# A change to a kernel

A Trainium2 kernel in raw Bass. Each change is traced through the code before it is run; then its result is given, and at the end why.

## The inputs

From the reference program:

~~~python
D_MODEL = 1024
BATCH = 1
SEQ = 256
DEPTH = 2
HEAD_DIM = 64
N_RET = 6
N_NSA = 6
N_KV = 2
HPG = N_NSA // N_KV
N_GM = 4
GM_DIM = 64
RET_W = N_RET * HEAD_DIM
NSA_W = N_NSA * HEAD_DIM
GM_W = N_GM * GM_DIM
MIX_W = RET_W + NSA_W + GM_W
RET_CHUNK = 128
CMP_LEN = 32
CMP_STRIDE = 16
SEL_BLOCK = 64
N_SEL = 16
WINDOW = 512
Q_BLOCK = 128
GM_CHUNK = 128
N_BUCKETS = 32
MAX_DISTANCE = 128
ROPE_THETA = 10000.0
D_FF = -(-8 * D_MODEL // (3 * 256)) * 256
SPLIT_SIZES = (RET_W, RET_W, RET_W, RET_W, NSA_W, 3 * 2 * N_KV * HEAD_DIM, 3 * N_NSA, 2 * GM_W)
IN_W = sum(SPLIT_SIZES)
EPS = 1e-6
BIG = 1e9
NEG = -1e30
DEPTH_2 = 1
D_MIX = D_MODEL
GLA_WIDTH = D_MIX // 2
S5_WIDTH = D_MIX - GLA_WIDTH
GLA_HEADS = 4
GLA_DV = GLA_WIDTH // GLA_HEADS
GLA_DK = GLA_DV // 2
GLA_LOWRANK = 16
GLA_TAU = 16.0
GLA_CHUNK = 64
S5_CH = 16
S5_GROUPS = S5_WIDTH // S5_CH
S5_STATE = 64
DT_MIN = 1e-3
DT_MAX = 1e-1
N_EXPERTS = 32
TOP_K = 4
D_FF_2 = D_MODEL
SWIGLU_ALPHA = 1.702
SWIGLU_LIMIT = 7.0
def setup_inputs(seed=0):
    out = dict(first_inputs(seed))
    for name, value in second_inputs(seed + 1).items():
        if name != "x":
            out[name + "_2"] = value
    return out
def setup_inputs(seed=0):
    import zlib
    import numpy as np
    out = dict(_drawn_inputs(seed))
    spreads = {}
    factors = {'nsa_q_gain': 8.0,
     'nsa_k_gain': 8.0,
     'gm_b': 3.543,
     'mix_post_g_2': 3.163,
     'ffn_post_g_2': 4.708,
     'b_alpha_2': 2.954,
     'gla_norm_g_2': 3.2,
     's5_lambda_re_2': 200.0,
     's5_lambda_im_2': 2.74,
     's5_log_dt_2': 2.872,
     's5_b_re_2': 13.504,
     's5_b_im_2': 10.036,
     's5_c_re_2': 3.508,
     's5_c_im_2': 3.536,
     's5_glu_b_2': 8.0,
     'router_b_2': 4.303,
     'exp_b_gu_2': 8.0,
     'exp_b_down_2': 8.0}
    for name, (base, spread) in spreads.items():
        noise = np.random.default_rng([zlib.crc32(name.encode()), seed]).standard_normal(out[name].shape)
        drawn = base * np.exp(spread * noise) if base else spread * noise
        out[name] = __import__('jax').numpy.asarray(drawn.astype(out[name].dtype))
    for name, factor in factors.items():
        out[name] = (out[name] * factor).astype(out[name].dtype)
    return out
~~~

## The kernel

This version passes the check below. Parts that the changes do not touch are left out, as marked.

~~~python
from contextlib import ExitStack
import numpy as np
import concourse.bass as bass
from concourse import mybir
F32 = mybir.dt.float32
I32 = mybir.dt.int32
U32 = mybir.dt.uint32
ALU = mybir.AluOpType
ACT = mybir.ActivationFunctionType
AX_X = mybir.AxisListType.X
P = 128
T, TT = 256, 2
D, KC = 1024, 8
DEPTH = 2
# ... lines 15 to 17 left out
HD, NH = 64, 6
# ... lines 19 to 32 left out
NCMP = 15
WIN_BUCKETS = 32
PC_ATTN, PC_FFN, PC_QG, PC_KG, PC_GB, PC_PE, PC_WS, PC_W2 = 0, 8, 16, 17, 20, 24, 56, 568
PC_N = 568 + 128
K_ID, K_GAIN, K_FLIP, K_COS, K_SIN, K_DEC, K_TRI = 0, 128, 136, 264, 328, 392, 392 + 6 * 256
# ... lines 38 to 42 left out
K_ALL = K_EM + 128
# ... lines 44 to 50 left out
Q_GG = 802 + 1024
Q_N = Q_GG + 2
ENDS_AT = 64
DT, MAG, ANG, SIN_, COS_, T1, T2, ABR, ABI, FRE, FIM, GLB = (slice(16 * i, 16 * i + 16) for i in range(12))
# ... lines 55 to 103 left out
    def to(self, ins, sem, value):
        ins.then_inc(sem, 1)
        self.eng.wait_ge(sem, value)
# ... lines 107 to 110 left out
        assert self.n == self.steps, ("links in the loop", self.n, self.steps)
        self.base, self.n = self.start + trips * self.steps, 0
def attention_loads():
    return [("win", n) for n in range(5)] + [("cw1", 0)] + [("win", n) for n in range(5, WIN_BLOCKS)] + [("wout", n) for n in range(2)]
# ... lines 115 to 121 stand in the diff
    DOWN_ORDER += [(_j, which) for which in (FIRST, SECOND, SIXTH, FIFTH, FOURTH, THIRD, SEVENTH)]
DOWN_ORDER += [(DN_SLOTS - 2, which) for which in (FIRST, SECOND, SIXTH, FIFTH, THIRD)]
DOWN_ORDER += [(DN_SLOTS - 1, which) for which in (FIRST, SIXTH, SECOND, FIFTH, THIRD)]
DOWN_ORDER += [(_j, which) for which in (SEVENTH, FOURTH) for _j in (DN_SLOTS - 2, DN_SLOTS - 1)]
# ... lines 126 to 128 left out
def first_plan():
    blocks = [("gu", i) for i in range(FF_BLOCKS)] + [("dn", j) for j in range(DN_SLOTS)]
    due = [(max(0.0, k - LAYER_RING + 1.0), key) for k, key in enumerate(blocks) if k >= 2]
    for h in range(HALVES):
        over = next(b for b in range(len(CHUNKS)) if sum(CHUNKS[:b + 1]) >= 4 * (h - 1)) if h >= 2 else -1.0
        due.append((over + 0.7, ("ada", h)))
    return blocks[:2] + [("params", 0)] + [key for _, key in sorted(due, key=lambda one: one[0])]
def last_plan():
    keys = [("gu", 0), ("gu", 1), ("params", 1)] + [("gu", i) for i in range(2, FF_BLOCKS)] + [("dn", j) for j in range(DN_SLOTS)]
# ... lines 138 to 158 left out
PLACE, LOADS_BEFORE = place_loads()
USES_BEFORE = [n + (0, 0, 1, 1, 2, 2)[s] for s, n in enumerate(LOADS_BEFORE)]
SUMS_BEFORE = USES_BEFORE[3] + 2
def counts_before(steps):
    at, out = 0, {}
    for name, n in steps:
        out[name] = at
        at += n
    return out
# ... lines 168 to 171 left out
def slot_done(l, j):
    return max(down_done(l, j, which) for which in DOWN_BANK)
def sums_of(l, j):
# ... lines 175 to 181 stand in the diff
    ("n_hd_1", 4), ("u_ed", 1), ("al_d", 1), ("al_b", 1), ("al_q", 1), ("sc_d", 2), ("st_d", 1), ("go_d", 2), ("s5_d", 1), ("w_x2_0", 2), ("w_x2_1", 2), ("w_h1", 1),
    ("m_ch", 1), ("m_top", 1), ("m_gd", 1), ("m_cnt", 1), ("m_tab", 1), ("r_done", 2)])
def program(nc, a, out, scratch):
    ctx = ExitStack()
    with ctx:
# ... lines 187 to 190 left out
        mega = sb("mega", [P, 4096 * RING + TT * D + TT * IN_W])
        ring = mega[:, 0:4096 * RING].rearrange("p (s n) -> p s n", s=RING)
        x = sb("x", [P, TT, D])
        xn = mega[:, 4096 * RING:4096 * RING + TT * D].rearrange("p (t d) -> p t d", t=TT)
# ... lines 195 to 200 left out
        tenth = sb("tenth", [P, 4096])
        par = sb("par", [P, PC_N])
        bm = sb("bm", [P, NH, T])
        K = sb("K", [P, K_ALL])
        tmp = sb("tmp", [P, 1536])
        st = sb("st", [P, 256])
# ... lines 207 to 217 left out
        S = [ws[:, 2048 + 384 * i:2432 + 384 * i] for i in range(4)]
# ... lines 219 to 228 left out
        ident = K[:, K_ID:K_ID + P]
        bm_rows = bm[:, :, :].rearrange("p h t -> p (h t)")
        pf = proj[:, :, :].rearrange("p t c -> p (t c)")
        blf = late[:, 13 * T:13 * T + 4 * NCMP * 16]
# ... lines 233 to 240 left out
        tsums = ((pf[:, 3072:3584], pf[:, 3584:4096], blf[:, 0:512], pf[:, 5924:6436]),
                 (K[:, K_DEC:K_DEC + 512], K[:, K_DEC + 512:K_DEC + 1024], tmp[:, 512:1024], tmp[:, 1024:1536]))
        tsums = [[m.rearrange("p (k t) -> p k t", k=4) for m in each] for each in tsums]
        wsums = [[area[:, 1024 * i:1024 * i + 1024] for i in range(3)] for area in (pf, ring[:, 4, :])]
# ... lines 245 to 251 stand in the diff
        def quarters(i, l):
            wt = ring[:, PLACE[("gu", i), l][0], :].rearrange("p (k n) -> p k n", k=KC)
            return [[wt[:, 4 * kh:4 * kh + 4, 256 * nh:256 * nh + 256] for nh in range(2)] for kh in range(2)]
        def down_rows(j, l):
            return pf[:, 0:2048] if (j, l) == (DN_SLOTS - 1, 1) else ring[:, PLACE[("dn", j), l][0], 0:min(4096, 1024 * (FF_TILES - 4 * j))]
# ... lines 257 to 259 left out
        def act_tiles(j, l, t, h):
            if j < DN_SLOTS - 1:
                return act_T[l][2 * j + h][:, 256 * t:256 * t + 256]
            return act_T[l][2 * j][:, 256 * t + P * h:256 * t + P * h + P]
        def act_sum(j, i):
            n = 256 if j < DN_SLOTS - 1 else P
# ... lines 266 to 276 left out
        g_row = pf[:, 2048:4096]
        gate_rows = tenth[:, 0:2048]
        p2 = pf[:, 4096:4096 + Q_N]
        g_ffn = K[:, K_DEC:K_DEC + 1024]
        junk = K[:, K_DEC + 1024:K_DEC + 1536]
# ... lines 282 to 288 left out
        la, lb = tTf[:, 2048:2560], tTf[:, 2560:3072]
        alr = tTf[0:16, 3072:3328]
        bmf = bm[:, :, :].rearrange("p h t -> p (h t)")
# ... lines 292 to 304 stand in the diff
        zt = [K[:, K_DEC:K_DEC + 1024].rearrange("p (a n) -> p a n", a=2), xn[:, :, 512:1024]]
        yq = tTf[:, 1024:2048]
        dtile = [t.rearrange("p (a n) -> p a n", a=2) if len(t.shape) == 2 else t for t in (bmf[:, 0:1024], xn[:, :, 0:512], xn[:, :, 0:512], ssm[:, 0:2, :])]
        gst = [K[:, K_DEC + 1024:K_DEC + 1280], K[:, K_DEC + 1280:K_DEC + 1536], tmp[:, 1024:1280]]
        glu_w = post.rearrange("p (k n) -> p k n", k=4)
        bgu = bmf[:, 1024:1536]
        mgs, mth = tmp[:, 512:1024], K[:, K_DEC + 1024:K_DEC + 1536]
# ... lines 312 to 318 left out
        xr = par[:, 0:512]
# ... lines 320 to 343 left out
        freed = [sem(f"freed{i}") for i in range(RING)]
# ... lines 345 to 361 left out
        def _(sp):
            sp.dma_start(x[:, 0, :], a["x"][0, 0:P, :]).then_inc(g.s_id, 16)
            for n, (key, l) in enumerate(LOADS):
                if key[0] == "params":
                    sp.wait_ge(g.s_wo, TT * (l + 1))
                    sp.dma_start(p2, a["params_2"]).then_inc(g.r_par, 16)
                    if l == 0:
                        sp.dma_start(c_in, a["c_row"].broadcast_to([P, D])).then_inc(g.r_row, 16)
                    else:
                        sp.dma_start(ssm.rearrange("p i n -> p (i n)"), a["ssm_matrices"]).then_inc(g.r_ssm, 16)
                        sp.dma_start(post, a["post_gains"].broadcast_to([P, 2048])).then_inc(g.r_row, 16)
# ... lines 373 to 379 left out
                if key[0] == "glu":
                    sp.wait_ge(g.p_v, len(DOWN_ORDER) * DEPTH)
                    sp.dma_start(post, a["s5_glu_w"]).then_inc(g.r_glu, 16)
                    continue
                if (key, l) not in PLACE:
                    sp.wait_ge(g.s_gd, 1)
# ... lines 386 to 388 left out
                sp.wait_ge(freed[slot], use + 1)
                src, width = source_2(key) if key[0] in ("ada", "win2", "wout2") else source(key, l)
                if n == 0:
                    sp.dma_start(ring[:, slot, 0:width // 2], src[:, 0:width // 2]).then_inc(g.r_ssm, 16)
                    sp.dma_start(x[:, 1, :], a["x"][0, P:2 * P, :]).then_inc(g.s_x, 16)
                    sp.dma_start(ring[:, slot, width // 2:width], src[:, width // 2:width]).then_inc(landed[slot], 16)
                    continue
                if n == LAYER_RING - 1:
                    sp.wait_ge(g.s_b0, 1)
                    sp.dma_start(scratch, brow).then_inc(g.s_b1, 16)
                    sp.dma_start(K[:, K_FLIP:K_ALL], a["constants"][:, K_FLIP:K_ALL]).then_inc(g.s_k, 16)
# ... lines 400 to 402 left out
                sp.dma_start(ring[:, slot, 0:width], src).then_inc(landed[slot], 16)
            for s in FIRST_ORDER:
                sp.wait_ge(freed[s], USES_BEFORE[s] + 1)
                sp.dma_start(slot_of(0, s), a["exp_w"][0, s]).then_inc(landed[s], 16)
            sp.wait_ge(landed[3], 16 * LOADS_BEFORE[3] + 16)
            sp.dma_start(slot_of(1, 3), a["exp_w"][1, 3]).then_inc(landed[3], 16)
            sp.wait_ge(g.pe2, PE2["gl_p"] + 1)
            sp.wait_ge(landed[0], 16 * LOADS_BEFORE[0] + 16)
            sp.dma_start(slot_of(1, 0), a["exp_w"][1, 0]).then_inc(landed[0], 16)
            sp.wait_ge(g.dve2, DVE2["s5_d"] + 1)
            sp.wait_ge(landed[2], 16 * LOADS_BEFORE[2] + 16)
# ... lines 414 to 417 left out
            sp.wait_ge(landed[1], 16 * LOADS_BEFORE[1] + 16)
# ... lines 419 to 422 left out
            for e in range(1, N_EXPERTS):
                before, done = done, items_until(e - 1)
                for s in range(4 if e == 1 else 0, RING):
                    last = (s + 2) % RING
                    sp.wait_ge(freed[last], (before if s < 4 else done) + (USES_BEFORE[last] + 1))
                    sp.wait_ge(landed[s], 16 * (e + LOADS_BEFORE[s]))
# ... lines 429 to 434 left out
        def _(act):
            link = Link(act, g.s_act)
            act.dma_start(K[:, 0:K_FLIP], a["constants"][:, 0:K_FLIP]).then_inc(g.s_id, 16)
# ... lines 438 to 441 left out
            def decay_rows(q):
                tile = dtile[q].rearrange("p a (b t) -> p a b t", b=2)
                mag = s5v[:, MAG][:, 4 * q:4 * q + 4].rearrange("p (a b) -> p a b", a=2).unsqueeze(3)
                link(nc.scalar.activation(tile, mag.broadcast_to([P, 2, 2, T]), ACT.Copy))
                link.to(nc.scalar.activation(tile[:, :, :, 0:1], mag, ACT.Copy, scale=0.0), g.u_de, q + 1)
            for l in range(DEPTH):
# ... lines 448 to 459 left out
                for t in range(TT):
                    act.wait_ge(g.s_xt, TT * l + t + 1)
                    turned(g.s_ha, TT * l, t, (K[:, K_GAIN:K_GAIN + 8], par[:, PC_ATTN:PC_ATTN + 8])[l])
                    if l == 0 and t == 0:
                        act.dma_start(par[:], a["layer_params"][0]).then_inc(g.s_par, 16)
# ... lines 465 to 467 left out
                def projected(b):
                    act.wait_ge(g.s_pj, l * 14 + 2 * b + 2)
                    act.sem_inc(freed[PLACE[("win", b), l][0]], 1)
# ... lines 471 to 482 left out
                def exps(p):
                    for i in range(2):
# ... lines 485 to 487 left out
                        link(nc.scalar.activation(s[:, 0:256], s[:, 0:256], ACT.Exp, scale=-1.0, bias=st[:, 64 + 2 * c + 1:64 + 2 * c + 2],
                                                  accum_out=st[:, 96 + 2 * c + 1:96 + 2 * c + 2]))
                        link.to(nc.scalar.activation(s[:, 256:384], s[:, 256:384], ACT.Exp, scale=-1.0, bias=st[:, 64 + 2 * c:64 + 2 * c + 1],
                                                     accum_out=st[:, 96 + 2 * c:96 + 2 * c + 1]), g.s_ex, l * 12 + c + 1)
# ... lines 492 to 554 left out
                if l + 1 < DEPTH:
                    act.dma_start(par[:], a["layer_params"][l + 1]).then_inc(g.s_par, 16)
# ... lines 557 to 564 left out
                def fast_block(i):
# ... lines 566 to 575 left out
                    act.sem_inc(freed[PLACE[("gu", i), l][0]], 1)
                    link.to(nc.scalar.activation(th_T[:, 256:512], gate_1, ACT.Tanh, scale=0.5), g.s_th, l * (2 * FF_BLOCKS - 1) + 2 * i + 1)
                if l == 0:
                    act.wait_ge(g.dve2, DVE2["c_row"] + 1)
                    link.to(nc.scalar.activation(PS[:, 6:8, :], c_row.rearrange("p (b n) -> p b n", b=2), ACT.Copy), g.act2, ACT2["c_ps"] + 1)
                else:
                    act.wait_ge(g.dve2, DVE2["u_ang"] + 1)
                    link(nc.scalar.activation(s5v[:, MAG], s5v[:, MAG], ACT.Exp))
                    link(nc.scalar.activation(s5v[:, SIN_], s5v[:, ANG], ACT.Sin))
                    link.to(nc.scalar.activation(s5v[:, COS_], s5v[:, ANG], ACT.Sin, scale=0.5), g.act2, ACT2["u_sin"] + 1)
# ... lines 586 to 588 left out
                    fast_block(i)
                def freed_down(j):
                    if (("dn", j), l) in PLACE:
                        act.wait_ge(g.p_v, slot_done(l, j))
# ... lines 593 to 601 stand in the diff
                    for j in range(DN_SLOTS - 2, DN_SLOTS):
                        freed_down(j)
            act.wait_ge(g.dve2, DVE2["x_add_0"] + 1)
            link.to(nc.scalar.activation(tTf[:, 0:1024], x[:, 0, :], ACT.Square, accum_out=st[:, 230:231]), g.act2, ACT2["n_sq"] + 1)
            act.wait_ge(g.p_v, down_done(1, DN_SLOTS - 2, SEVENTH))
            act.wait_ge(g.dve2, DVE2["n_y_0"] + 1)
# ... lines 608 to 615 stand in the diff
            act.wait_ge(g.pe2, PE2["n_t"] + 1)
# ... lines 617 to 622 stand in the diff
                    link(shifted(c, 0, 4 + c // 4, 0))
            act.wait_ge(g.pe2, PE2["n_t"] + 2)
            for c in range(4, KC):
                link.to(shifted(c, 1, 7, 0), g.act2, ACT2["n_hc"] + c - 3)
            decay_rows(1)
# ... lines 628 to 636 left out
            copied(alr, PS[0:16, 5, 0:256], g.act2, ACT2["al_e"] + 1)
# ... lines 638 to 714 left out
            act.sem_inc(freed[PLACE[("wout2", 0), 1][0]], 1)
            mixed_squares(1, 1)
            act.sem_inc(freed[PLACE[("wout2", 1), 1][0]], 1)
# ... lines 718 to 736 left out
            with act.Fori(0, items) as n:
# ... lines 738 to 744 left out
                act.sem_inc(freed[5], 1)
                nc.scalar.activation(ysb, PS[:, 2, :], ACT.Copy).then_inc(g.m_ye, 1)
            for t in range(TT):
# ... lines 748 to 751 left out
                nc.scalar.activation(tbf[:, 1024 * t:1024 * t + 1024].rearrange("p (b n) -> p b n", b=2), PS[:, 4 + 2 * t:6 + 2 * t, :], ACT.Square,
                                     accum_out=st[:, 230 + t:231 + t]).then_inc(g.m_fs, 1)
        @block.vector
        def _(v):
# ... lines 756 to 781 left out
            def chunk(n):
# ... lines 783 to 794 left out
                if c == 3:
                    v.sem_inc(freed[slot], 1)
# ... lines 797 to 810 left out
            def conditions():
                v.wait_ge(g.act2, ACT2["c_th"] + 1)
                link.to(v.scalar_tensor_tensor(c_row, c_junk, 1.0, c_in, ALU.add, ALU.mult), g.dve2, DVE2["c_row"] + 1)
            def angles():
                v.wait_ge(g.r_par, 32)
                v.wait_ge(g.act2, ACT2["u_dt"] + 1)
# ... lines 817 to 823 left out
            def cosines():
                v.wait_ge(g.act2, ACT2["u_sin"] + 1)
                link(v.tensor_tensor(s5v[:, COS_], s5v[:, COS_], s5v[:, COS_], ALU.mult))
                link.to(v.tensor_scalar(s5v[:, COS_], s5v[:, COS_], -2.0, 1.0, ALU.mult, ALU.add), g.dve2, DVE2["u_cs"] + 1)
            def state_matrices():
                link(v.tensor_tensor(s5v[:, ABR], s5v[:, MAG], s5v[:, COS_], ALU.mult))
                link(v.tensor_scalar(s5v[:, ABR], s5v[:, ABR], -1.0, None, ALU.add))
                link(v.tensor_tensor(s5v[:, ABI], s5v[:, MAG], s5v[:, SIN_], ALU.mult))
                lre, lim = p2[:, Q_LRE:Q_LRE + 16], p2[:, Q_LIM:Q_LIM + 16]
                link(v.tensor_tensor(s5v[:, T1], lre, lre, ALU.mult))
                link(v.tensor_tensor(s5v[:, T2], lim, lim, ALU.mult))
                link(v.tensor_tensor(s5v[:, T1], s5v[:, T1], s5v[:, T2], ALU.add))
                link(v.reciprocal(s5v[:, T1], s5v[:, T1]))
                link(v.tensor_tensor(s5v[:, FRE], s5v[:, ABR], lre, ALU.mult))
                link(v.tensor_tensor(s5v[:, T2], s5v[:, ABI], lim, ALU.mult))
                link(v.tensor_tensor(s5v[:, FRE], s5v[:, FRE], s5v[:, T2], ALU.add))
                link(v.tensor_tensor(s5v[:, FRE], s5v[:, FRE], s5v[:, T1], ALU.mult))
                link(v.tensor_tensor(s5v[:, FIM], s5v[:, ABI], lre, ALU.mult))
                link(v.tensor_tensor(s5v[:, T2], s5v[:, ABR], lim, ALU.mult))
# ... lines 843 to 868 stand in the diff
            for l in range(DEPTH):
                def turned(done, n, t, gain):
                    link.to(v.tensor_tensor(hT[:, 0:4, P * t:P * t + P], PS[:, 4 + 2 * t, :].rearrange("p (c m) -> p c m", c=4),
                                            gain[:, 0:4].unsqueeze(2).broadcast_to([P, 4, P]), ALU.mult), done, n + t + 1)
# ... lines 873 to 974 left out
                v.sem_inc(freed[PLACE[("cw1", 0), l][0]], 1)
# ... lines 976 to 1063 left out
                for t in range(TT):
                    aux = tmp[:, 0:384].rearrange("p (h d) -> p h d", d=HD)
# ... lines 1066 to 1068 left out
                for t in range(TT):
                    v.wait_ge(g.s_wo, TT * l + t + 1)
                    if t == 1:
                        v.sem_inc(freed[PLACE[("wout", 1), l][0]], 1)
                        v.sem_inc(freed[4], 1)
                        v.sem_inc(freed[5], 1)
# ... lines 1075 to 1133 left out
                def act_sums(j):
                    n = 4 * (DN_SLOTS * l + j)
                    a11, a12, a21, a22 = (act_tiles(j, l, t, h) for t in range(TT) for h in range(2))
                    s1, s2, s3, s4 = (act_sum(j, i) for i in range(4))
# ... lines 1138 to 1145 left out
                def first_block():
# ... lines 1147 to 1158 left out
                    else:
                        v.wait_ge(g.act2, ACT2["c_ps"] + 1)
                    v.wait_ge(g.s_gv, l + 1)
                    v.sem_inc(freed[PLACE[("gu", 0), l][0]], 1)
# ... lines 1163 to 1170 left out
                def fast_block(i):
# ... lines 1172 to 1194 left out
                    v.sem_inc(g.e_x, 1)
                    next_sums(i, (4,))
                    if i == FF_BLOCKS - 1:
# ... lines 1198 to 1205 stand in the diff
                        v.wait_ge(g.p_v, slot_done(l, j - 1))
                    act_sums(j + 1)
                    condition(FF_BLOCKS + j, 0, 1)
                    v.wait_ge(g.p_v, down_done(l, j, FIFTH))
                    down_sums(j + 1, (1, 2))
                    if j + 1 == DN_SLOTS - 1:
                        down_sums(j + 1, (3, 4))
                    condition(FF_BLOCKS + j, 1, 2)
                    if j + 1 < DN_SLOTS - 1:
                        down_sums(j + 1, (3,))
# ... lines 1216 to 1221 stand in the diff
                    def product(which):
                        v.wait_ge(g.p_v, down_done(l, DN_SLOTS - 1, which))
                        return PS[:, DOWN_BANK[which], :]
# ... lines 1225 to 1251 left out
            def first_scaled():
                v.wait_ge(g.act2, ACT2["n_sq"] + 1)
                link.to(scaled(0), g.dve2, DVE2["n_y_0"] + 1)
            summed_up(lambda t, ins: link.to(ins, g.dve2, DVE2[f"x_add_{t}"] + 1), first_scaled)
            v.wait_ge(g.act2, ACT2["n_sq1"] + 1)
            link(scaled(1))
            link.to(v.tensor_scalar(xn[:, 1, :], x[:, 1, :], st[:, 237:238], None, ALU.mult), g.dve2, DVE2["n_xn_1"] + 1)
            v.wait_ge(g.pe2, PE2["n_t"] + 2)
            for c in range(4):
                link.to(shifted(c, 1, 6, 0), g.dve2, DVE2["n_hd_1"] + c + 1)
            def rotated(q):
                er, ei = (etab[q][:, i, :].rearrange("p (a b t) -> p a b t", a=2, b=2) for i in range(2))
# ... lines 1264 to 1270 stand in the diff
                link(v.tensor_tensor(z2[q % 2].rearrange("p i (j t) -> p i j t", j=4),
                                     etab[q][:, 0, :].rearrange("p (j t) -> p j t", j=4).unsqueeze(1).broadcast_to([P, 2, 4, T]),
                                     PS[:, 0:4, :].rearrange("p j (i t) -> p i j t", i=2), ALU.mult))
                link(v.tensor_tensor(t0, ei, bi_, ALU.mult))
                link.to(v.tensor_tensor(t1, ei, br_, ALU.mult), g.u_bd, q + 1)
                link(v.tensor_tensor(zr, zr, t0, ALU.add))
                link(v.tensor_tensor(zi, zi, t1, ALU.subtract))
            def scanned(q):
                v.wait_ge(g.u_de, q + 1)
                n = 1024 if q in (0, 3) else 512
                rows = [bmf[:, 0:1024]] if q == 0 else [tbf[:, 0:1024]] if q == 3 else [xn[:, a, 0:512] for a in range(TT)]
# ... lines 1282 to 1309 left out
            v.wait_ge(g.act2, ACT2["al_l"] + 1)
# ... lines 1311 to 1314 left out
            v.wait_ge(g.act2, ACT2["al_ln"] + 1)
# ... lines 1316 to 1323 left out
            v.wait_ge(g.act2, ACT2["al_x"] + 1)
# ... lines 1325 to 1392 left out
            v.wait_ge(g.s_gd, 1)
# ... lines 1394 to 1471 left out
            with v.Fori(0, items) as n:
# ... lines 1473 to 1482 left out
                v.wait_ge(freed[3], n + SUMS_BEFORE)
# ... lines 1484 to 1507 left out
        def _(pe):
# ... lines 1509 to 1522 left out
            for s in range(LAYER_RING):
                pe.sem_inc(freed[s], 1)
# ... lines 1525 to 1530 left out
            for l in range(DEPTH):
# ... lines 1532 to 1538 left out
                def first_rows():
                    w0 = ring[:, PLACE[("win", 0), 0][0], 0:KC * WIDTH[0]].rearrange("p (k n) -> p k n", k=KC)
                    def part(t, ks):
# ... lines 1542 to 1553 left out
                    part(0, range(4, KC)).then_inc(g.s_pj, 1)
                    pe.wait_ge(g.s_hd, 2)
                    pe.wait_ge(g.s_ha, 2)
                    part(1, range(KC)).then_inc(g.s_pj, 1)
# ... lines 1558 to 1721 left out
                def mixed(t, tiles, nhs=(0, 1)):
                    for nh in nhs:
# ... lines 1724 to 1726 left out
                        if 2 in tiles and t == 1 and nh == 0:
                            ins.then_inc(freed[PLACE[("wout", 0), l][0]], 1)
# ... lines 1729 to 1797 left out
                for t in range(TT):
                    pe.wait_ge(g.s_mre, TT * l + t + 1)
                    mixed(t, (0, 1, 2)).then_inc(g.s_wo, 1)
# ... lines 1801 to 1804 left out
                def first_block():
                    wt = arrived(("gu", 0), l).rearrange("p (k n) -> p k n", k=KC)
                    for part in range(2):
# ... lines 1808 to 1818 left out
                        ins.then_inc((g.s_gu, g.s_gv)[part], 1)
# ... lines 1820 to 1824 left out
                def fast_block(i):
# ... lines 1826 to 1828 left out
                    s1, s2, s4 = sums_like(l, b11)
# ... lines 1830 to 1856 left out
                def down_product(j, which):
# ... lines 1858 to 1864 left out
                    s1, s2, s4 = down_sums_of(l, j)
                    def product(left, right):
# ... lines 1867 to 1869 left out
                        ins.then_inc(g.p_v, 1)
# ... lines 1871 to 1910 left out
            def rows(key, t, bank, ks):
                wt = landed_2(key)
                for k in ks:
                    ins = pe.matmul(PS[:, bank, :], hT[:, k, P * t:P * t + P], wt[:, k, :], start=k == 0, stop=k == KC - 1)
                return ins
# ... lines 1916 to 1920 left out
            def inputs(q):
# ... lines 1922 to 1924 left out
                for j in range(4):
                    part = slice(32 * j, 32 * j + 32)
# ... lines 1927 to 1929 left out
            def outputs(q):
# ... lines 1931 to 1933 left out
                srcs = (pp2[q % 2][:, 0, :], etab[q][:, 1, :], etab[q][:, 0, :], pp2[q % 2][:, 1, :])
# ... lines 1935 to 1939 left out
            def idle_products(n, bank):
                for _ in range(n):
                    pe.matmul(PS[:, bank, :], ident, K[:, K_ONE:K_ONE + 512], start=True, stop=True)
            pe.wait_ge(g.act2, ACT2["n_xa"] + 1)
# ... lines 1944 to 1953 stand in the diff
                pe.wait_ge(g.dve2, DVE2["n_hd_1"] + i + 1)
                pe.matmul(PS[:, 5, 0:256], w0[:, i, 0:P], hT[:, i, :], start=i == 0, stop=False)
# ... lines 1956 to 1962 stand in the diff
            columns(("win2", 0), 1, 6, 0).then_inc(g.u_p, 1)
            columns(("win2", 0), 2, 7, 0).then_inc(g.u_p, 1)
            inputs(1)
            columns(("win2", 0), 3, 6, 0).then_inc(g.u_p, 1)
            pe.wait_ge(g.u_p, 4)
            pe.sem_inc(freed[PLACE[("win2", 0), 1][0]], 1)
            wl = p2[:, Q_WL:Q_WL + 128].rearrange("p (k n) -> p k n", k=KC)
# ... lines 1970 to 1976 stand in the diff
            ins.then_inc(g.pe2, 1)
            rows(("win2", 2), 0, 4, (5, 6, 7)).then_inc(g.vo_p, 1)
            inputs(2)
            pe.wait_ge(g.vo_e, 1)
            for f in range(2):
                ins = columns(("win2", 1), f, 4, 256 * f)
            ins.then_inc(g.qk_p, 1)
            pe.wait_ge(g.dve2, DVE2["al_d"] + 1)
            for f in range(2):
                ins = columns(("win2", 1), 2 + f, 5, 256 * f)
            ins.then_inc(g.qk_p, 1)
            pe.wait_ge(g.qk_e, 1)
            pe.wait_ge(g.dve2, DVE2["u_cm"] + 1)
            outputs(0)
            pe.wait_ge(g.qk_p, 2)
            pe.sem_inc(freed[PLACE[("win2", 1), 1][0]], 1)
            inputs(3)
            rows(("win2", 2), 1, 6, range(KC)).then_inc(g.vo_p, 1)
# ... lines 1995 to 1997 left out
            pe.sem_inc(freed[PLACE[("win2", 2), 1][0]], 1)
            rows(("win2", 3), 0, 7, range(KC)).then_inc(g.vo_p, 1)
            outputs(2)
            pe.wait_ge(g.u_c, 2)
            pe.sem_inc(freed[3], 1)
# ... lines 2003 to 2015 left out
            pe.wait_ge(g.act2, ACT2["ke_e"] + 1)
# ... lines 2017 to 2022 left out
            rows(("win2", 3), 1, 6, range(KC)).then_inc(g.vo_p, 1)
            pe.wait_ge(g.vo_p, 4)
            pe.sem_inc(freed[PLACE[("win2", 3), 1][0]], 1)
# ... lines 2026 to 2033 left out
            for pair in range(2):
                for c in (1, 2, 3):
                    for h in (2 * pair, 2 * pair + 1):
                        half, part = slice(64 * (h % 2), 64 * (h % 2) + 64), slice(64 * (c % 2), 64 * (c % 2) + 64)
# ... lines 2038 to 2052 left out
            for s in (2, 4, 5):
                pe.sem_inc(freed[s], 1)
# ... lines 2055 to 2085 left out
            def logits(t):
                pe.matmul(PS[:, 2 + t, 256:288], lgT[:, t, :], K[:, K_I32:K_I32 + 32], start=True, stop=True).then_inc(g.pe2, 1)
# ... lines 2088 to 2092 left out
            pe.matmul(PS[:, 0, 0:32], ident, p2[:, Q_RB:Q_RB + 32], start=False, stop=True).then_inc(g.pe2, 1)
# ... lines 2094 to 2170 left out
            def item(n, r):
                pe.wait_ge(g.m_xge, n + 1)
                for s in range(3):
# ... lines 2174 to 2177 left out
                    ins.then_inc(freed[s], 1)
# ... lines 2179 to 2182 left out
                sums(r, 3, 1, 1).then_inc(freed[3], 1)
# ... lines 2184 to 2197 left out
                for c in range(KC):
# ... lines 2199 to 2205 left out
                    if c == 3:
                        ins.then_inc(freed[s], 1)
# ... lines 2208 to 2226 left out
        def _(pool):
            link = Link(pool, g.u_pl)
            pool.wait_ge(g.s_k, 16)
            for l in range(DEPTH):
# ... lines 2231 to 2233 left out
                cos, sin = (K[:, o:o + 64].rearrange("p (t f) -> p t f", t=TT).unsqueeze(2).broadcast_to([P, TT, 6, 32]) for o in (K_COS, K_SIN))
                aux = raux.rearrange("p (t h f) -> p t h f", t=TT, h=6)
                for i in range(2):
# ... lines 2237 to 2244 left out
                    link(pool.tensor_tensor(aux, src[:, :, :, 0, :], sin, ALU.mult))
                    link.to(pool.tensor_tensor(dst[:, :, :, 1, :], dst[:, :, :, 1, :], aux, ALU.add), g.s_rope, 2 * l + i + 1)
                if l == 0:
                    pool.wait_ge(g.s_wo, TT)
                    for u in range(1, FF_BLOCKS + 1):
                        key, m = ("gu", u) if u < FF_BLOCKS else ("dn", 0), sums_of(0, u - 1)
                        (b11, b12), (b21, b22) = quarters(u, 0) if u < FF_BLOCKS else down_quarters(0, 0)
                        s1, s2, s4 = sums_like(0, b11)
# ... lines 2253 to 2256 left out
                            pool.wait_ge(g.t_x, m)
                        link.to(pool.tensor_tensor(s1, b12, b11, ALU.subtract), g.t_w, m + 1)
                        link.to(pool.tensor_tensor(s2, b22, s1, ALU.subtract), g.t_w, m + 2)
# ... lines 2260 to 2286 stand in the diff
                    link(pool.tensor_tensor(b1, b0, cw, ALU.mult))
                    link(pool.tensor_tensor(aux, a0, sw, ALU.mult))
                    ins = pool.tensor_tensor(b1, b1, aux, ALU.add)
                    w *= 2
# ... lines 2291 to 2299 stand in the diff
                if i == 0:
# ... lines 2301 to 2311 stand in the diff
                pool.wait_ge(g.u_sc, q + 1)
                if q >= 2:
                    pool.wait_ge(g.u_c, q - 1)
                er, ei, zr = etab[q][:, 0, :], etab[q][:, 1, :], z2[q % 2][:, 0, :]
                link(pool.tensor_tensor(pp2[q % 2][:, 0, :], er, zr, ALU.mult))
                link.to(pool.tensor_tensor(pp2[q % 2][:, 1, :], ei, zr, ALU.mult), g.u_pa, q + 2)
            rw3, rws3 = (m.rearrange("p (k e) -> p k e", k=KC) for m in (rw, rws))
            link(pool.tensor_tensor(rws3, rw3, shift_f.unsqueeze(2).broadcast_to([P, KC, 32]), ALU.mult))
            link.to(pool.tensor_tensor(rw3, rw3, gain_f.unsqueeze(2).broadcast_to([P, KC, 32]), ALU.mult), g.u_pa, 6)
# ... lines 2321 to 2324 left out
            link.to(pool.tensor_copy(g_ffn, g_row[:, 1024:2048]), g.u_pa, 7)
            link.to(pool.tensor_scalar(iota_less, K[:, K_IOTA:K_IOTA + P], -64.0, None, ALU.add), g.u_pa, 8)
            for slot in range(RING):
                pool.wait_ge(landed[slot], LOADS_BEFORE[slot] * 16 + 16)
# ... lines 2329 to 2331 left out
            with pool.Fori(1, items) as n:
                e = pool.value_load(item_i[0:1, bass.ds(n, 1)], min_val=0, max_val=N_EXPERTS - 1)
                for slot in range(RING):
                    pool.wait_ge(landed[slot], (e + LOADS_BEFORE[slot]) * 16 + 16)
# ... lines 2336 to 2356 left out
        rows = slice(64 * half, 64 * half + 64)
# ... lines 2358 to 2405 left out
        tile, rows, half = g // 8, 16 * (g % 8), 64 * (g % 2)
# ... lines 2407 to 2422 left out
~~~

## The check

Each version is built for the chip and then run in the instruction-level simulator with its race detector on. The run must end, and the outputs must be finite and agree with the reference within bounds. A version can fail by a data race, a semaphore race, a deadlock, NaN or inf, wrong values, a read of memory that it has not written, or a refusal by the build. The simulator fills memory that was never written with NaN and refuses most reads of bytes that still belong to an earlier tile.

## Change 1, to the kernel above

~~~diff
--- before.py
+++ after.py
@@ -115,7 +115,7 @@
 RING, LAYER_RING = 6, 4
 FIRST, SIXTH, FIFTH, SEVENTH, THIRD, SECOND, FOURTH = range(1, 8)
 HALVES, MODS = 12, 6
-CHUNKS = (0, 4, 3, 4, 4, 3, 4, 3, 4, 3, 2, 3, 3, 3, 3, 2, 0)
+CHUNKS = (0, 3, 3, 4, 4, 4, 3, 4, 3, 4, 2, 3, 3, 3, 3, 2, 0)
 DN_SLOTS = (FF_BLOCKS + 1) // 2
 DOWN_ORDER = [(0, which) for which in (FIRST, SECOND, FOURTH, SIXTH, FIFTH, THIRD, SEVENTH)]
 for _j in range(1, DN_SLOTS - 2):
@@ -175,7 +175,7 @@
     return 2 * ((FF_BLOCKS - 1 + DN_SLOTS) * l + j)
 PE2 = counts_before([("n_t", 2), ("al_p", 1), ("al_m", 1), ("ke_p", 1), ("sc_p", 1), ("dl_p", 1), ("o_p", 1), ("ot_p", 1), ("gl_p", 1),
     ("w_o", 4), ("w_t0", 1), ("w_lc", 1), ("w_lr0", 1), ("w_t1", 2), ("w_ls0", 1), ("w_lr1", 1), ("w_ls1", 1), ("m_rk", 1), ("m_gp", 1), ("m_bd", 1)])
-ACT2 = counts_before([("c_th", 1), ("c_ps", 1), ("u_dt", 1), ("u_sin", 1), ("n_sq", 1), ("n_xa", 1), ("n_sq1", 1), ("n_ha", 1), ("n_hb", 1), ("n_hc", 4), ("al_e", 1), ("al_l", 1), ("al_ln", 1), ("al_x", 1), ("ke_e", 1),
+ACT2 = counts_before([("c_th", 1), ("c_ps", 1), ("u_dt", 1), ("u_sin", 1), ("n_sq", 1), ("n_xa", 1), ("n_ha", 1), ("n_sq1", 1), ("n_hb", 1), ("n_hc", 4), ("al_e", 1), ("al_l", 1), ("al_ln", 1), ("al_x", 1), ("ke_e", 1),
     ("sg_t", 1), ("o_sq", 2), ("ot_e", 1), ("gl_s", 4), ("w_s1_0", 2), ("w_s2_0", 2), ("w_s1_1", 2), ("w_h0", 1), ("w_lc", 1), ("w_l0", 1), ("w_s2_1", 2), ("w_h1", 1), ("w_l1", 1),
     ("m_exp", 1), ("m_gc", 1)])
 DVE2 = counts_before([("c_row", 1), ("u_ang", 1), ("u_cs", 1), ("u_cm", 1), ("x_add_0", 1), ("n_y_0", 1), ("x_add_1", 1), ("n_xn_1", 1),
@@ -245,7 +245,7 @@
         act_T = [[tbf[:, 512 * i:512 * i + 512] for i in range(4)] + [tenth[:, 2048 + 512 * i:2560 + 512 * i] for i in range(4)] +
                  [tTf[:, 512 * i:512 * i + 512] for i in range(2)] + [tbf[:, 2048:2560]],
                  [tTf[:, 512 * i:512 * i + 512] for i in range(2)] + [ring[:, 4, 3072 + 512 * i:3584 + 512 * i] for i in range(2)] +
-                 [tenth[:, 2048 + 512 * i:2560 + 512 * i] for i in range(4)] + [tenth[:, 512 * i:512 * i + 512] for i in range(2)] + [bm_rows[:, 1024:1536]]]
+                 [tenth[:, 2048 + 512 * i:2560 + 512 * i] for i in range(4)] + [pf[:, 5924:6436], K[:, K_DEC + 1024:K_DEC + 1536]] + [bm_rows[:, 1024:1536]]]
         xnf = mega[:, 4096 * RING:4096 * RING + TT * D]
         e1, e5, e6, p16, p167 = (hTf[:, 256 * i:256 * i + 256] for i in range(5))
         gate_1 = gs_T[1][:, 0:256]
@@ -292,13 +292,13 @@
         eb, ee = bmf[:, 0:512], bmf[:, 512:1024]
         ke = bmf[:, 1024:1536].rearrange("p (t c) -> p t c", t=TT)
         vv2 = tmp[:, 0:1024].rearrange("p (t c) -> p t c", t=TT)
-        s5v, ph = blf[:, 300:492], blf[:, 500:516]
+        s5v, ph = blf[:, 300:492], blf[:, 500:532]
         mc = st[:, 120:152]
         c_in, c_junk, c_row = tmp[:, 512:1536], tenth[:, 0:1024], tenth[:, 1024:2048]
-        paux = par[:, 0:512]
         og, sgate = xn[:, :, 0:512], xn[:, :, 512:1024]
         sct = [half.rearrange("p (c t) -> p c t", c=4) for half in (par[:, 0:512], pf[:, Q_N + 4096:Q_N + 4608])]
         osq = hTf[:, 1024:2048]
+        pair_tab = [ring[:, 3 + 2 * a, :].rearrange("p (b i j t) -> p b i j t", b=2, i=2, j=4) for a in range(2)]
         etab = [ring[:, 3 + 2 * (q // 2), 2048 * (q % 2):2048 * (q % 2) + 2048].rearrange("p (i n) -> p i n", i=2) for q in range(4)]
         z2 = [ring[:, 4, 2048 * i:2048 * i + 2048].rearrange("p (i n) -> p i n", i=2) for i in range(2)]
         pp2 = [ring[:, 2, 2048 * i:2048 * i + 2048].rearrange("p (i n) -> p i n", i=2) for i in range(2)]
@@ -593,9 +593,9 @@
                         act.sem_inc(freed[PLACE[("dn", j), l][0]], 1)
                 for j in range(DN_SLOTS - 2):
                     freed_down(j)
-                    if l == DEPTH - 1 and j == 1:
-                        act.wait_ge(g.dve2, DVE2["u_cm"] + 1)
-                        decay_rows(0)
+                if l == DEPTH - 1:
+                    act.wait_ge(g.dve2, DVE2["u_cm"] + 1)
+                    decay_rows(0)
                 act.wait_ge(g.p_v, down_done(l, DN_SLOTS - 1, FIRST))
                 link.to(nc.scalar.activation(th_T, PS[:, DOWN_BANK[FIRST], :], ACT.Copy), g.s_re, 2 * l + 2)
                 if l == 0:
@@ -608,8 +608,6 @@
             link.to(nc.scalar.activation(xn[:, 0, :], x[:, 0, :], ACT.Copy, scale=st[:, 236:237]), g.act2, ACT2["n_xa"] + 1)
             act.wait_ge(g.p_v, slot_done(1, DN_SLOTS - 2))
             act.sem_inc(freed[PLACE[("dn", DN_SLOTS - 2), 1][0]], 1)
-            act.wait_ge(g.dve2, DVE2["x_add_1"] + 1)
-            link.to(nc.scalar.activation(xn[:, 1, :], x[:, 1, :], ACT.Square, accum_out=st[:, 231:232]), g.act2, ACT2["n_sq1"] + 1)
             def shifted(c, t, bank, col):
                 return nc.scalar.activation(hT[:, c, P * t:P * t + P], PS[:, bank, P * (c % 4):P * (c % 4) + P], ACT.Identity,
                                             bias=mc[:, col + c:col + c + 1], scale=mc[:, col + 8 + c:col + 9 + c])
@@ -617,6 +615,8 @@
             for c in range(KC):
                 if c == 3:
                     link.to(shifted(c, 0, 4, 0), g.act2, ACT2["n_ha"] + 1)
+                    act.wait_ge(g.dve2, DVE2["x_add_1"] + 1)
+                    link.to(nc.scalar.activation(xn[:, 1, :], x[:, 1, :], ACT.Square, accum_out=st[:, 231:232]), g.act2, ACT2["n_sq1"] + 1)
                 elif c == 7:
                     link.to(shifted(c, 0, 5, 0), g.act2, ACT2["n_hb"] + 1)
                 else:
@@ -843,26 +843,27 @@
                 link(v.tensor_tensor(s5v[:, FIM], s5v[:, FIM], s5v[:, T2], ALU.subtract))
                 link(v.tensor_tensor(s5v[:, FIM], s5v[:, FIM], s5v[:, T1], ALU.mult))
                 link(v.tensor_scalar(s5v[:, GLB][:, 0:4], p2[:, Q_GLB:Q_GLB + 4], 0.5, None, ALU.mult))
-            def output_matrices():
+            def output_matrices(part):
                 v.wait_ge(g.r_ssm, 32)
                 cre, cim = (ssm[:, i, :].rearrange("p (j m) -> p j m", j=16) for i in (2, 3))
                 fr, fi = (s5v[:, f].unsqueeze(2).broadcast_to([P, 16, 32]) for f in (FRE, FIM))
                 t1, t2 = (bmf[:, 512 * i:512 * i + 512].rearrange("p (j m) -> p j m", j=16) for i in range(2))
                 t3 = cneg.rearrange("p (j m) -> p j m", j=16)
-                link(v.tensor_tensor(t1, cre, fr, ALU.mult))
-                link(v.tensor_tensor(t2, cim, fi, ALU.mult))
-                link(v.tensor_tensor(t1, t1, t2, ALU.subtract))
-                link(v.tensor_tensor(t3, cre, fi, ALU.mult))
-                link(v.tensor_tensor(t2, cim, fr, ALU.mult))
-                link(v.scalar_tensor_tensor(t3, t3, -1.0, t2, ALU.mult, ALU.subtract))
-                link(v.tensor_copy(cre, t1))
-                link.to(v.tensor_scalar(cim, t1, -1.0, None, ALU.mult), g.dve2, DVE2["u_cm"] + 1)
-                link(v.tensor_scalar(p2[:, Q_GG:Q_GG + 1], p2[:, Q_GG:Q_GG + 1], 0.5, None, ALU.mult))
+                if part == 0:
+                    link(v.tensor_tensor(t1, cre, fr, ALU.mult))
+                    link(v.tensor_tensor(t2, cim, fi, ALU.mult))
+                    link(v.tensor_tensor(t1, t1, t2, ALU.subtract))
+                if part == 1:
+                    link(v.tensor_tensor(t3, cre, fi, ALU.mult))
+                    link(v.tensor_tensor(t2, cim, fr, ALU.mult))
+                    link(v.scalar_tensor_tensor(t3, t3, -1.0, t2, ALU.mult, ALU.subtract))
+                if part == 2:
+                    link(v.tensor_copy(cre, t1))
+                    link.to(v.tensor_scalar(cim, t1, -1.0, None, ALU.mult), g.dve2, DVE2["u_cm"] + 1)
+                    link(v.tensor_scalar(p2[:, Q_GG:Q_GG + 1], p2[:, Q_GG:Q_GG + 1], 0.5, None, ALU.mult))
             def beside(i):
                 if i == 2:
                     state_matrices()
-                if i == 4:
-                    output_matrices()
             link.to(v.memset(st[:, 244:245], 0.0), g.s_tab, 1)
             link.to(v.memset(tmp[:, 0:640], 0.0), g.s_tab, 2)
             v.wait_ge(g.s_id, 32)
@@ -1198,8 +1199,6 @@
                         act_sums(0)
                     v.wait_ge(g.s_th, l * (2 * FF_BLOCKS - 1) + 2 * i + 1)
                     link(v.scalar_tensor_tensor(th_T[:, 256:512], th_T[:, 256:512], 1.0, gate_1, ALU.add, ALU.mult))
-                    if l == DEPTH - 1 and i == 8:
-                        v.wait_ge(g.s_gd, 1)
                     link.to(v.scalar_tensor_tensor(act_T[l][i], th_T, 0.5, us_T, ALU.mult, ALU.mult), g.s_actv, l * FF_BLOCKS + i + 1)
                 def down_slot(j):
                     if j >= 1:
@@ -1216,6 +1215,8 @@
                         v.wait_ge(g.p_v, down_done(l, j, FOURTH))
                         down_sums(j + 1, (4,))
                     condition(FF_BLOCKS + j, 2, 3)
+                    if l == DEPTH - 1 and j < 3:
+                        output_matrices(j)
                 def summed_up(done, between):
                     r1, r2 = th_T, us_T
                     (x00, x01), (x10, x11) = ([x[:, t, 512 * nh:512 * nh + 512] for nh in range(2)] for t in range(TT))
@@ -1264,7 +1265,7 @@
                 zr, zi = (z2[q % 2][:, i, :].rearrange("p (a b t) -> p a b t", a=2, b=2) for i in range(2))
                 t0, t1 = (z.rearrange("p a (b t) -> p a b t", b=2) for z in zt)
                 br_, bi_ = (PS[:, 0:4, 256 * i:256 * i + 256].rearrange("p (a b) t -> p a b t", a=2) for i in range(2))
-                v.wait_ge(g.u_e, q + 1)
+                v.wait_ge(g.u_e, q // 2 + 1)
                 if q == 0:
                     v.wait_ge(freed[4], LOADS_BEFORE[4] + 2)
                 v.wait_ge(g.u_bu, q + 1)
@@ -1944,10 +1945,10 @@
             turn_rows(0, 4, g.pe2)
             idle_products(2, 3)
             pe.wait_ge(g.act2, ACT2["n_ha"] + 1)
-            rows(("win2", 2), 0, 4, (0,))
+            rows(("win2", 2), 0, 4, (0, 1))
             pe.wait_ge(g.dve2, DVE2["n_xn_1"] + 1)
             turn_rows(1, 6, g.pe2)
-            rows(("win2", 2), 0, 4, (1,))
+            rows(("win2", 2), 0, 4, (2,))
             pe.wait_ge(g.act2, ACT2["n_hb"] + 1)
             w0 = landed_2(("win2", 0))
             for i in range(4):
@@ -1956,7 +1957,7 @@
                 pe.wait_ge(g.act2, ACT2["n_hc"] + i + 1)
                 ins = pe.matmul(PS[:, 5, 0:256], w0[:, 4 + i, 0:P], hT[:, 4 + i, :], start=False, stop=i == 3)
             ins.then_inc(g.u_p, 1)
-            rows(("win2", 2), 0, 4, (2,))
+            rows(("win2", 2), 0, 4, (3,))
             pe.wait_ge(g.r_ssm, 32)
             pe.wait_ge(g.dve2, DVE2["u_ed"] + 1)
             inputs(0)
@@ -1970,7 +1971,7 @@
             for k in range(KC):
                 ins = pe.matmul(PS[0:16, 5, 0:256], wl[:, k, :], hT[:, k, :], start=k == 0, stop=k == KC - 1)
             ins.then_inc(g.pe2, 1)
-            rows(("win2", 2), 0, 4, (3, 4))
+            rows(("win2", 2), 0, 4, (4,))
             pe.wait_ge(g.act2, ACT2["al_e"] + 1)
             for p in range(2):
                 ins = pe.matmul(PS[:, 5, 256 * p:256 * p + 256], p2[0:16, Q_WA + P * p:Q_WA + P * p + P], alr, start=True, stop=True)
@@ -2260,27 +2261,26 @@
             pool.wait_ge(g.dve2, DVE2["u_cs"] + 1)
             pool.wait_ge(g.s_hd2, TT * DEPTH)
             pool.wait_ge(g.s_ha2, TT * DEPTH)
-            def table(q):
-                er, ei = (etab[q][:, i, :].rearrange("p (j t) -> p j t", j=4) for i in range(2))
-                cos, sin = (s5v[:, c][:, 4 * q:4 * q + 4].unsqueeze(2) for c in (COS_, SIN_))
-                link(pool.memset(er[:, :, 0:1], 1.0))
-                link(pool.memset(ei[:, :, 0:1], 0.0))
-                link(pool.tensor_copy(er[:, :, 1:2], cos))
-                link(pool.tensor_copy(ei[:, :, 1:2], sin))
+            def tables(a):
+                er, ei = (pair_tab[a][:, :, i] for i in range(2))
+                cos, sin = (s5v[:, c][:, 8 * a:8 * a + 8].rearrange("p (b j) -> p b j", b=2) for c in (COS_, SIN_))
+                link(pool.memset(er[:, :, :, 0], 1.0))
+                link(pool.memset(ei[:, :, :, 0], 0.0))
+                link(pool.tensor_copy(er[:, :, :, 1], cos))
+                link(pool.tensor_copy(ei[:, :, :, 1], sin))
+                pw = ph.rearrange("p (i b j) -> p i b j", i=4, b=2)
                 w = 2
                 while w < T:
-                    c1, s1 = (m[:, :, w - 1:w] for m in (er, ei))
-                    pw = ph.rearrange("p (i j) -> p i j", i=4).unsqueeze(3)
+                    c1, s1 = (m[:, :, :, w - 1] for m in (er, ei))
                     link(pool.tensor_tensor(pw[:, 0], c1, cos, ALU.mult))
                     link(pool.tensor_tensor(pw[:, 1], s1, sin, ALU.mult))
                     link(pool.tensor_tensor(pw[:, 2], c1, sin, ALU.mult))
                     link(pool.tensor_tensor(pw[:, 3], s1, cos, ALU.mult))
                     link(pool.tensor_tensor(pw[:, 0], pw[:, 0], pw[:, 1], ALU.subtract))
                     link(pool.tensor_tensor(pw[:, 2], pw[:, 2], pw[:, 3], ALU.add))
-                    cw = pw[:, 0].broadcast_to([P, 4, w])
-                    sw = pw[:, 2].broadcast_to([P, 4, w])
-                    a0, b0, a1, b1 = er[:, :, 0:w], ei[:, :, 0:w], er[:, :, w:2 * w], ei[:, :, w:2 * w]
-                    aux = paux[:, 0:4 * w].rearrange("p (j t) -> p j t", j=4)
+                    cw, sw = (pw[:, i].unsqueeze(3).broadcast_to([P, 2, 4, w]) for i in (0, 2))
+                    a0, b0, a1, b1 = er[:, :, :, 0:w], ei[:, :, :, 0:w], er[:, :, :, w:2 * w], ei[:, :, :, w:2 * w]
+                    aux = g_row[:, 0:8 * w].rearrange("p (b j t) -> p b j t", b=2, j=4)
                     link(pool.tensor_tensor(a1, a0, cw, ALU.mult))
                     link(pool.tensor_tensor(aux, b0, sw, ALU.mult))
                     link(pool.tensor_tensor(a1, a1, aux, ALU.subtract))
@@ -2291,9 +2291,12 @@
                     if w < T:
                         link(ins)
                     else:
-                        link.to(ins, g.u_e, q + 1)
+                        link.to(ins, g.u_e, a + 1)
             pool.wait_ge(freed[3], LOADS_BEFORE[3] + 1)
-            table(0)
+            pool.wait_ge(g.s_wo, TT * DEPTH)
+            tables(0)
+            pool.wait_ge(freed[5], LOADS_BEFORE[5] + 2)
+            tables(1)
             pool.wait_ge(g.r_row, 64)
             for i in range(2):
                 ins = pool.tensor_tensor(g_row[:, 1024 * i:1024 * i + 1024], gate_rows[:, 1024 * i:1024 * i + 1024], post[:, 1024 * i:1024 * i + 1024], ALU.mult)
@@ -2301,11 +2304,8 @@
                     link(ins)
                 else:
                     link.to(ins, g.s_gd, 1)
-            table(1)
-            pool.wait_ge(freed[5], LOADS_BEFORE[5] + 2)
-            table(2)
-            table(3)
             link(pool.memset(sct[0], 0.0))
+            pool.wait_ge(g.p_v, slot_done(1, DN_SLOTS - 2))
             link.to(pool.memset(sct[1], 0.0), g.u_pa, 1)
             pool.wait_ge(freed[2], LOADS_BEFORE[2] + 1)
             for q in range(4):
~~~

### Trace

1. The diff, in order.
 - `CHUNKS` redistributes the conditioning chunks over blocks.
 - `ACT2` puts `n_ha` before `n_sq1`.
 - `act_T[1][8]` and `[9]` move from `tenth[:, 0:1024]` to `pf[:, 5924:6436]` and `K[:, K_DEC+1024:K_DEC+1536]`.
 - `ph` grows from 16 to 32 columns, `paux` goes, `pair_tab` is new.
 - `decay_rows(0)` moves behind the `freed_down` loop.
 - The ScalarE square of `x[:, 1, :]` moves behind the shift of c=3.
 - `output_matrices` splits into three parts, run in down slots 0 to 2.
 - VectorE loses its `s_gd` wait at i=8.
 - `rotated` waits `u_e` at `q // 2 + 1`.
 - The PE `rows(("win2", 2), 0, 4, ...)` calls are regrouped.
 - Pool builds tables in pairs, both before `s_gd`, and gains waits on `s_wo` and `p_v`.

2. CHUNKS. The old list sums to 34 over entries 1 to 10, plus 3+3+3+3+2 = 48. The new entries 3,3,4,4,4,3,4,3,4,2 also give 34, again 48 = 12 halves of 4. Cumulative counts are 0,3,6,10,14,18,21,25,28,32,34 against 0,4,7,11,15,18,22,25,29,32,34, never ahead of the old ones. `first_plan` derives the ada due times from the same list: h=2 becomes due at 2.7 in place of 1.7, when 6 chunks have passed. The body of `place_loads` is left out, so the new placement cannot be printed; its consumers index `PLACE`.

3. ACT2 order. ScalarE issues `n_xa`, then c=0,1,2, then c=3 with `n_ha`, then the square with `n_sq1`, then c=4..7 with `n_hb`. That is the new list's order, one count each. Can it close a cycle? The square waits on `x_add_1`, which VectorE issues in `summed_up`, before its own wait on `n_sq1`. PE passes `n_ha` without `x_add_1`, and `n_xn_1` follows `n_sq1`. No cycle. The square writes `xn[:, 1, :]` and VectorE then overwrites it after `n_sq1`, which orders the pair.

4. PE rows. The k sequence is now (0,1), (2), (3), (4), (5,6,7): each once, k=0 first with start, k=7 last with stop. `n_ha` covers hT chunks 0 to 3, so k=0..3 have data. k=4 comes after `n_hb` was waited on. Bank 4 is overwritten only after `n_ha`, when c=0..3 have been read from it. This group closes cleanly.

5. act_T. The list is 2+2+4+2+1 = 11 entries for 11 blocks. Q_N = 802+1024+2 = 1828, so `p2` ends at 4096+1828 = 5924, exactly where entry 8 begins, and pf ends at 2·3218 = 6436. Entry 8 does not touch `p2`, nor `pf[:, 0:2048]` with the last down rows. Entry 9 occupies the last two decay heads: K_TRI = 1928 = 392+1536, so it stays inside the decay area. It is written at i=9 of layer 1, past that layer's attention. `tsums[1]` takes K_DEC to K_DEC+1024 and leaves this half alone.

6. Entry 8 equals `sct[1]`, which Pool clears. Can the clear precede the readers? Its new guard is `pool.wait_ge(g.p_v, slot_done(1, DN_SLOTS - 2))`. Tiles 8 and 9 feed slot 4. In `DOWN_ORDER` slot 4 ends with FOURTH, after all its other products, and among those are the ones that consume the VectorE sums of the same tiles. PE raises `p_v` through `then_inc` on the matmuls, which the Trainium skill's PSUM page calls a completion signal. Direct reads and sums are both behind it.

7. Tables. `pair_tab[a]` has 2·2·4·256 = 4096 columns; block b starts at 2048b and i at 1024i, the layout of `etab[2a+b]`. cos is `8a:8a+8` split as (2,4), the two old four-column groups. Run by hand: w=2 reads index 1, writes 2..3 and uses aux 0:16; w=16 uses aux 0:128; w=128 writes 128..255 and uses aux 0:1024, inside g_row's 2048. `ph` 4·2·4 = 32 fits at 500:532 of 960. Each operand keeps at most three free dimensions and lies in SBUF, so Pool may use it. q=0,1 wait `u_e` 1 and q=2,3 wait 2; Pool posts 1 and 2.

8. The aux target `pf[:, 2048:4096]` is proj storage in attention. The new `pool.wait_ge(g.s_wo, TT * DEPTH)` puts the first write behind both mixes of layer 1. `tsums[0]` overlaps it, but `s5v`, live in layer 1, already lies in `tsums[0]`'s third area, so that set belongs to layer 0. Pool's later product overwrites aux after `link.to` has waited.

9. `output_matrices`. t1 in `bmf[:, 0:512]` is written in slot 0 and read in slot 2; t2 is scratch within a part. Could something overwrite t1 in between? `decay_rows(0)` writes there only after `u_cm`, posted in part 2. `act_T[1][10]` is columns 1024:1536. The old ScalarE wrote this region from slot 1 onward, so it was then free of down-phase temporaries. The `act_sum` areas are partly left out. `u_cm` still precedes `x_add_0` in `DVE2`.

10. The ScalarE wait on `u_cm` comes after `freed_down(3)`. VectorE reaches part 2 at the end of `down_slot(2)`, whose `p_v` waits are on products of slots up to 2. PE needs no decay row there. No cycle.

11. Removed `s_gd` wait at i=8. It protected `gate_rows` in `tenth[:, 0:1024]`, which entries 8 and 9 no longer use. Did it also protect `post` from the glu load, which waits only on `p_v`? SP waits on `s_gd` for a key outside `PLACE`, and `down_rows` shows `("dn", 5)` of layer 1 living in pf, outside the ring. That load precedes the last down products, so glu remains behind `s_gd` if line 385 handles it. VectorE keeps its later `s_gd` wait before its g_row use.

12. The same SP wait raises another question: `s_gd` now comes after `pool.wait_ge(freed[5], LOADS_BEFORE[5] + 2)`. If slot 5 held dn 4, its release would need slot 4 finished, hence slot 5's FIRST product, hence dn 5, hence `s_gd`: a hang. Any earlier tenant of ring slot 5 is released without dn 5. The placement lines are left out, and nothing printed puts dn 4 there. Slot 3's wait already stood before `s_gd`.

13. Weighing: counters, indices and aliases agree. The riskiest new access is act tile 8 sharing bytes with `sct[1]`, closed by the Pool wait on `slot_done(1, DN_SLOTS - 2)`. The remaining exposure is the `freed[5]` wait ahead of `s_gd`, a possible hang that no printed line establishes. The forecast is a pass.

Verdict before the run: it passes the check (chance of passing: 66 in 100).

### Result

The version passed the check. It also gave the right result on a Trainium2 chip.

## Why change 1 passed

A near version failed with a data race:

~~~text
RaceCondition: Single-core race (core 0)
WRITE(mega) without proper synchronization with prior op WRITE(mega) which is Pool instruction #233, but this WRITE is only synchronized with Pool instructions through #53.
Prior Instruction I-10250 :  PL Memset wait:S[u_pl]>=196 out=[dt.float32@mega_set+32548:[[33060, 128], [1, 512]]] mode=Const constant=0  update:S[u_pa]++1
[cut]
~~~

From that version to this one:

~~~diff
--- before.py
+++ after.py
@@ -2306,4 +2306,5 @@
                     link.to(ins, g.s_gd, 1)
             link(pool.memset(sct[0], 0.0))
+            pool.wait_ge(g.p_v, slot_done(1, DN_SLOTS - 2))
             link.to(pool.memset(sct[1], 0.0), g.u_pa, 1)
             pool.wait_ge(freed[2], LOADS_BEFORE[2] + 1)
~~~

The weakest place is the new home of `act_T[1][8]`, `pf[:, 5924:6436]`. `Q_N + 4096` is 5924, so `sct[1]` is the same 512 columns, and Pool clears it. Before the change tile 8 lay in `tenth`, so the clear and the tile shared no bytes.

The near version has no `pool.wait_ge(g.p_v, slot_done(1, DN_SLOTS - 2))`. Its message names Pool's Memset at `mega_set+32548`, 512 wide, updating `u_pa`. `pf` begins at 4096·6 + 2048 = 26624, and 26624 + 5924 = 32548, so this is the clear of `sct[1]`. The other write is cut from the message; it is likely VectorE's write of tile 8, synchronized with Pool only through #53 while the Memset is #233.

With the wait, the clear follows the last product of down slot 4. That slot consumes tiles 8 and 9. VectorE's write of tile 8 and PE's reads therefore come first. `p_v` is raised by `ins.then_inc(g.p_v, 1)` on the matmul, and the PSUM page says such an update fires on completion. The deciding rule, from the message, is that two writes to the same bytes by different engines need a synchronized order; the aliasing comes from the code. The version also gave the right result on a chip.

The trace in hindsight. Step 6 decided it: it found that entry 8 and `sct[1]` share bytes and closed this with the `p_v` wait, the one line the near version lacks. Steps 2, 9, 11 and 12 lean on left-out lines: the body of `place_loads`, some `act_sum` areas, and the SP branch for keys outside `PLACE`. The doubt in step 12, `freed[5]` ahead of `s_gd`, is settled by the pass: no hang. That step did not use the printed `v.sem_inc(freed[5], 1)` under `if t == 1:`, one release per layer, two in all, which likely accounts for the `+ 2`.

To carry over. When a tile is moved into bytes that another engine clears for a later phase, compute both ranges in the base buffer, then check that the clear waits on a completion count covering the tile's last reader.
